# A change to a kernel

A Trainium2 kernel in raw Bass. Each change is traced through the code before it is run; then its result is given, and at the end why.

## The inputs

From the reference program:

~~~python
D_MODEL = 1024
BATCH = 1
SEQ = 256
DEPTH = 2
N_A = DEPTH // 2
N_B = DEPTH - N_A
PLE_DIM = 256
EPS = 1e-6
NEG = -1e30
BIG = 1e30
RET_HEADS = D_MODEL // 256
RET_QK_DIM = D_MODEL // RET_HEADS
RET_V_DIM = 2 * RET_QK_DIM
RET_QK_W = RET_HEADS * RET_QK_DIM
RET_V_W = RET_HEADS * RET_V_DIM
RET_CHUNK = 128
ROPE_BASE = 10000.0
NSA_DK = 128
NSA_DV = 128
NSA_W = 2 * D_MODEL
NSA_HEADS = NSA_W // NSA_DV
NSA_GROUPS = 4
NSA_HPG = NSA_HEADS // NSA_GROUPS
NSA_KV_W = NSA_GROUPS * NSA_DK
CMP_LEN = 32
CMP_STRIDE = 16
CMP_HIDDEN = 256
SEL_BLOCK = 64
N_SEL = 16
WIN = 512
Q_BLOCK = 128
DEPTH_2 = 1
CHUNK = 128
A_GROUPS = 8
A_GROUP_DIM = D_MODEL // A_GROUPS
A_WIDTH = A_GROUPS * A_GROUP_DIM
B_HEADS = 8
B_QK_DIM = 64
B_V_DIM = 2 * B_QK_DIM
B_QK_WIDTH = B_HEADS * 2 * B_QK_DIM
B_WIDTH = B_HEADS * B_V_DIM
ROPE_THETA = 10000.0
LN_EPS = 1e-5
RMS_EPS = 1e-5
DEEPNORM_ALPHA = (2 * DEPTH_2) ** 0.25
DEEPNORM_BETA = (8 * DEPTH_2) ** -0.25
IN_WIDTH = sum(IN_SIZES)
def setup_inputs(seed=0):
    out = dict(first_inputs(seed))
    for name, value in second_inputs(seed + 1).items():
        if name != "x":
            out[name + "_2"] = value
    return out
def setup_inputs(seed=0):
    import zlib
    import numpy as np
    out = dict(_drawn_inputs(seed))
    spreads = {}
    factors = {'ret_norm': 3.101,
     'ret_gn': 6.519,
     'kv_norm': 8.0,
     'cmp_pe_k': 8.0,
     'cmp_pe_v': 26.574,
     'nsa_norm': 8.0,
     'ple_norm': 24.772,
     'final_norm': 3.001,
     'a_ln_g_2': 8.0,
     'a_ln_b_2': 45.459,
     'a_b_s_2': 8.0,
     'b_lam_q1_2': 3.611,
     'b_lam_k1_2': 8.0,
     'b_lam_q2_2': 64.0,
     'b_lam_k2_2': 64.0,
     'b_subln_g_2': 31.88}
    for name, (base, spread) in spreads.items():
        noise = np.random.default_rng([zlib.crc32(name.encode()), seed]).standard_normal(out[name].shape)
        drawn = base * np.exp(spread * noise) if base else spread * noise
        out[name] = __import__('jax').numpy.asarray(drawn.astype(out[name].dtype))
    for name, factor in factors.items():
        out[name] = (out[name] * factor).astype(out[name].dtype)
    return out
~~~

## The kernel

This version passes the check below. Parts that the changes do not touch are left out, as marked.

~~~python
from contextlib import ExitStack
import numpy as np
import concourse.bass as bass
from concourse import mybir
F32 = mybir.dt.float32
F32R = mybir.dt.float32r
I32 = mybir.dt.int32
ALU = mybir.AluOpType
ACT = mybir.ActivationFunctionType
AX_X = mybir.AxisListType.X
P = 128
D = 1024
T = 256
MT = T // P
KD = D // P
# ... lines 16 to 21 left out
CMP_LEN, CMP_STRIDE, CMP_HID = 32, 16, 256
NCMP = (T - CMP_LEN) // CMP_STRIDE + 1
NBLK = NG * NCMP
# ... lines 25 to 40 left out
CH = 2048
MISC = 4
WARM = (4, 1)
HALF = 512
def shape_constants():
    f = np.float32
    part = np.arange(P)
    cols = {}
# ... lines 49 to 78 left out
class Plan:
# ... lines 80 to 89 left out
        self.blocks = {}
        self.opened = 0
    def block(self, name, chunks, orient, xt):
        self.blocks[name] = dict(chunks=chunks, orient=orient, xt=xt)
    def half(self, name, i, part, rows=False):
# ... lines 95 to 140 left out
    def raws(self):
# ... lines 142 to 144 left out
        at = 0
        for c, (_, _, ks, width, *_) in enumerate(self.chunks):
            if c < small:
                i, at = at // CH, at + len(ks) * width
# ... lines 149 to 196 left out
    for i, part in enumerate(["kc", "vc", "ks", "vs", "kw", "vw"]):
# ... lines 198 to 221 left out
def tensor_order(plan):
# ... lines 223 to 267 left out
    r("ks", [0])
    r("cmp_k", [0])
    r("ks", [1])
# ... lines 271 to 290 left out
    for g in range(NG):
# ... lines 292 to 295 left out
        for part in range(2):
            for hd in range(2 * part, 2 * part + 2):
                m("S", g, 1, hd)
                m("T", g, 1, hd)
            plan.half(fill[1][0], fill[1][1], part)
# ... lines 301 to 373 left out
    m("mT", 0)
    m("mT", 1)
    plan.half("wb1", 1, 1)
    r("wo0", [0])
    m("mT", 2)
    m("mT", 3)
    r("wo1", [0])
    for part in range(MT):
        plan.half("wo0", 1, part)
        plan.half("wo1", 1, part)
def xt_order():
# ... lines 385 to 397 left out
    o += [(n, j) for n in ("yaT", "obT", "mT") for j in range(4)]
    return {n: i for i, n in enumerate(o)}
def xt_needed(name, i, j):
# ... lines 401 to 412 left out
    if name in ("kc", "vc", "ks", "vs", "kw", "vw"):
# ... lines 414 to 426 left out
    if name.startswith("wo"):
        return ("mT", two)
    return ("norm", "fin", two)
def build(nc, w, consts, ret_consts, out):
    plan = Plan()
    weight_blocks(plan, w)
    tensor_order(plan)
    plan.slots(plan.chunk_no[("ks", 1)], plan.upto[("T", NG - 1, 1, HPG - 1)] + AHEAD)
# ... lines 435 to 437 left out
    with ExitStack() as ctx:
        def sb(name, shape, dt=F32):
            return ctx.enter_context(nc.sbuf_tensor(name, shape, dt))
        def sem(name):
            return ctx.enter_context(nc.semaphore(name))
        raw = [sb(f"raw{i}", [P, CH]) for i in range(RAW_SLOTS)]
        whi = [sb(f"whi{i}", [P, CH], F32R) for i in range(SPLIT_SLOTS)]
        wlo = [sb(f"wlo{i}", [P, CH], F32R) for i in range(SPLIT_SLOTS)]
        xhi = {s: sb(f"xhi{s}", [P, KD, T], F32R) for s in "ABC"}
        xlo = {s: sb(f"xlo{s}", [P, KD, T], F32R) for s in "ABC"}
        phi = sb("phi", [P, 2, T], F32R)
        plo = sb("plo", [P, 2, T], F32R)
        keysA_last = sb("keysA_last", [P, KEYS_A], F32R)
        h = sb("h", [P, MT, D])
# ... lines 452 to 454 left out
        head = sb("head", [P, P + KD])
        cbuf = sb("cbuf", [P, sum(const_w[k] for k in CONST_ORDER + list(COLUMNS))])
        cv, at = {"ident": head[:, 0:P], "ret": head[:, P:P + KD]}, 0
        for k in CONST_ORDER + list(COLUMNS):
            cv[k] = cbuf[:, at:at + const_w[k]]
            at += const_w[k]
        ident = cv["ident"]
        gains = sb("gains", [P, 2, D])
        gain = [gains[:, i] for i in range(2)]
        p_in = sb("p_in", [P, PLE // P, T])
# ... lines 465 to 471 stand in the diff
        ARENA = 15104
        arena = sb("arena", [P, ARENA])
        here = [0]
        regions = {}
        def carve(name, n, shape=None, start=None):
            a = here[0] if start is None else start
            here[0] = a + n
# ... lines 479 to 497 left out
        rc, at = {}, 0
        for k in RET_CONST_ORDER:
            rc[k] = rbuf[:, at:at + const_w[k]]
            at += const_w[k]
# ... lines 502 to 514 left out
        blk = [carve(f"blk{i}", CMP_LEN * NBLK) for i in range(2)]
# ... lines 516 to 518 left out
        for i, K in enumerate((P, T)):
# ... lines 520 to 523 left out
        keysA = [[(keysA7[:, 4 * lo + g] if 4 * lo + g < 7 else keysA_last[:]) for g in range(NG)] for lo in range(2)]
        keysB8 = wlo[SPLIT_SLOTS - 1][:].rearrange("p (g n) -> p g n", n=2 * P)
        keysB = [[keysB8[:, 4 * lo + g] for g in range(NG)] for lo in range(2)]
# ... lines 527 to 555 left out
        rot = sb("rot", [P, 2, MT, BQK // 2])
        posi = sb("posi", [P, MT], I32)
# ... lines 558 to 599 left out
        dve_step = sem("dve_step")
# ... lines 601 to 626 left out
        ob_copied = sem("ob_copied")
        normed_heads_ready = sem("normed_heads_ready")
        silu_zb_ready = sem("silu_zb_ready")
        gates_ready = sem("gates_ready")
        gates_used = sem("gates_used")
        merged_ready = sem("merged_ready")
        lam_ready = sem("lam_ready")
# ... lines 634 to 639 stand in the diff
        scaled = sem("scaled")
        branch_gates_ready = sem("branch_gates_ready")
        keys_hi_ready = sem("keys_hi_ready")
        keys_lo_ready = sem("keys_lo_ready")
        queries_hi_ready = sem("queries_hi_ready")
        vcmp_hi_ready = sem("vcmp_hi_ready")
        stack_zero = sem("stack_zero")
# ... lines 647 to 657 left out
        def bank(*name):
            return mps[(plan.misc_no[name] - shift) % MISC]
# ... lines 660 to 665 left out
            eng.wait_ge(misc_full[i % MISC], i // MISC + 1)
        def pair(name):
            return acc[plan.block_no[name] % 2]
        def block_wait(eng, name):
            eng.wait_ge(chunk_used, plan.done_at[name])
        nat_no = {n: i for i, n in enumerate(n for n in plan.block_no if plan.blocks[n]["orient"] == "nat")}
        def tile_wait(eng, name, m):
            if m == 0:
                eng.wait_ge(first_tile, nat_no[name] + 1)
            else:
                block_wait(eng, name)
        block_names, misc_names = list(plan.block_no), list(plan.misc_no)
        freed, roots_done = {}, {}
        def signal(semaphore):
            count = [0]
            def on(ins):
                count[0] += 1
                ins.then_inc(semaphore, 1)
                return semaphore, count[0]
            return on
        NORMS = ["ret", "ple0", "kv", "ple1", "fin"]
        ones = gains[:, 0, 0:P]
        def first_columns(k):
            at_ = k // 4 * T
            return bank("norm", "ret", k % 4)[:, at_:at_ + T]
# ... lines 691 to 696 left out
        def raw_part(c):
            i, at, _ = plan.raw[c]
            return raw[i][:, at:at + len(plan.chunks[c][2]) * plan.chunks[c][3]]
# ... lines 700 to 704 left out
        def _(sp):
            for m in range(MT):
                sp.dma_start(h[:, m], w["x"][0, m * P:m * P + P]).then_inc(x_in[m], 16)
            for c, (key, src, ks, width, *_) in enumerate(plan.chunks):
                if plan.raw_before[c] is not None:
                    sp.wait_ge(lo_done, plan.pieces_upto[plan.raw_before[c] + 1])
                n = len(ks) * width
# ... lines 712 to 725 left out
        def _(pool):
# ... lines 727 to 731 left out
            def load_gain(n):
                src, slot = broadcast[n]
                pool.dma_start(gain[slot], src.to_broadcast([P, D])).then_inc(gain_in[slot], 16)
# ... lines 735 to 756 left out
            for i, kv in enumerate("kv"):
# ... lines 758 to 765 left out
            for i, nm_ in enumerate(["b_lam_q1_2", "b_lam_k1_2", "b_lam_q2_2", "b_lam_k2_2"]):
# ... lines 767 to 786 left out
            for m in range(MT):
                rsqrt(ms[:, m:m + 1], rstd[:, m:m + 1], 1)
                if m == 0:
                    roots_done["out"] = pows[0]
                    pool.wait_ge(gain_in[0], 48)
                    for b in range(2):
                        pool.wait_ge(scaled, b + 1)
                        piece = h[:, 0, b * HALF:b * HALF + HALF]
                        nc.gpsimd.tensor_tensor(piece, piece, gain[0][:, b * HALF:b * HALF + HALF], ALU.add)\
                            .then_inc(first_rows_out, 1)
        @block.scalar
        def _(act):
            done = [0]
            xts = [0]
            def split_until(n):
                while done[0] < min(n, len(plan.chunks)):
# ... lines 803 to 806 left out
                    for piece in plan.pieces[c]:
                        nc.scalar.activation(whi[plan.slot[c]][:, piece], raw_part(c)[:, piece], ACT.Copy)\
# ... lines 809 to 820 left out
            def square(m, nb, piece=None):
                if piece is not None:
                    act.wait_ge(residual_piece, piece)
                if ssq_last:
                    act.wait_ge(*ssq_last.pop())
                ssq_last.append(ssq_on(nc.scalar.activation(
                    junk[:, 0:HALF], h[:, m, nb * HALF:nb * HALF + HALF], ACT.Square, scale=float(D) ** -0.5,
                    accum_out=ssq[:, m, nb:nb + 1])))
            def squares(first, nb):
                for m in range(MT):
                    square(m, nb, first + nb * MT + m + 1)
# ... lines 832 to 843 left out
            def norm_hi_pair(n, s, j):
                for k in (2 * j, 2 * j + 1):
                    ins = nc.scalar.activation(xhi[s][:, k], bank("norm", n, j)[:, (k % 2) * T:(k % 2) * T + T],
# ... lines 847 to 862 left out
            for m in range(MT):
                act.wait_ge(x_in[m], 16)
                for nb in range(2):
                    square(m, nb)
                split_until(len(FIRST_CUTS) + m)
            def y_hi(hd):
                act.wait_ge(const_in, 16)
                for j in range(2):
                    misc_wait(act, "onT", hd, j)
                    for f in range(2):
                        k = 4 * hd + 2 * j + f
                        ins = nc.scalar.activation(xhi["BC"[k // KD]][:, k % KD], bank("onT", hd, j)[:, f * T:f * T + T],
# ... lines 875 to 911 left out
            def ple_gate(n):
                act.wait_ge(root_done, roots_done[("ple0", "ple1", "fin")[n]])
                roots = (rstd, rstd, root_fin)[n]
                for i in range(2):
                    name = f"ple{n}_{i}"
                    split_until(plan.ahead(plan.upto[name], AHEAD if n else AHEAD - i))
                    for m in range(MT):
                        tile_wait(act, name, m)
# ... lines 920 to 943 left out
            def sparse_attention():
# ... lines 945 to 955 left out
                def hidden_T(i):
# ... lines 957 to 959 left out
                    else:
                        whole = bank("hidT", i)
# ... lines 962 to 1092 left out
            def second_block():
# ... lines 1094 to 1163 left out
                for st in plan.sched[start:]:
                    if st[0] == "chunk":
                        name, last = st[1], st[4]
# ... lines 1167 to 1194 left out
                for b in range(2):
                    piece = h[:, 0, b * HALF:b * HALF + HALF]
                    nc.scalar.activation(piece, piece, ACT.Copy, scale=rstd[:, 0:1]).then_inc(scaled, 1)
            second_block()
        @block.vector
        def _(dve):
# ... lines 1201 to 1206 left out
            def split_until(n):
                while done[0] < min(n, len(plan.chunks)):
                    c = done[0]
                    for i, piece in enumerate(plan.pieces[c]):
                        dve.wait_ge(hi_done, plan.pieces_upto[c] + i + 1)
                        nc.vector.tensor_tensor(wlo[plan.slot[c]][:, piece], raw_part(c)[:, piece],
                                                whi[plan.slot[c]][:, piece].bitcast(F32),
                                                ALU.subtract).then_inc(lo_done, 1)
                    done[0] += 1
            def link(ins):
                reached = step_on(ins)
                dve.wait_ge(*reached)
                return reached
# ... lines 1220 to 1267 left out
            def residual(names, n, s):
                for i, name in enumerate(names):
                    split_until(plan.ahead(plan.upto[name], AHEAD - i if n == "ple0" else AHEAD))
                    for m in range(MT):
                        tile_wait(dve, name, m)
                        piece = h[:, m, i * HALF:i * HALF + HALF]
# ... lines 1274 to 1279 left out
            def ple_add(n, norm):
                for i in range(2):
                    split_until(plan.ahead(plan.upto[f"ple{n}_{i}"], AHEAD - i if norm == "kv" else AHEAD))
                    dve.wait_ge(ple_emb_ready, 2 * n + 2 if n < 2 else 6)
                    for m in range(MT):
# ... lines 1285 to 1289 left out
                        piece = h[:, m, i * HALF:i * HALF + HALF]
# ... lines 1291 to 1389 left out
            def sparse_attention():
                blk_on, sc_on, pr_on, yg_on = (
                    signal(blocks_ready), signal(scores_done), signal(probs_ready), signal(group_gated_ready))
                def cmp_lo(i):
# ... lines 1394 to 1398 left out
                    for half in range(2):
                        x = cmp_x(half)
                        ins = nc.vector.tensor_tensor(x[:, :, SECOND:CMP_ROWS], b[:, 16 * half:16 * half + 16],
                                                      x[:, :, 0:NBLK].bitcast(F32), ALU.subtract)
                    xt_on(ins)
                def blocks(i, name):
                    before_block(name)
                    pe_rows = cv[("pe_k", "pe_v")[i]]
                    dst = blk[i].rearrange("p (l g n) -> p l g n", l=CMP_LEN, g=NG)
                    for b in range(2):
                        ps = pair(name)[b]
                        whole = ps[:]
                        win = bass.AP(whole.tensor, whole.offset,
                                      [whole.ap[0], (1, CMP_LEN), (T, 2), (CMP_STRIDE, NCMP)])
                        add = pe_rows.unsqueeze(2).unsqueeze(3).to_broadcast([P, CMP_LEN, 2, NCMP])
                        ins = nc.vector.tensor_tensor(dst[:, :, 2 * b:2 * b + 2, :], win, add, ALU.add)
                    freed[name] = blk_on(ins)
                key_lo_on = signal(keys_lo_ready)
                def keys_lo(name, at_, n):
                    dve.wait_ge(keys_hi_ready, n)
                    for b in range(2):
                        src = pair(name)[b][:].rearrange("p (a t) -> p a t", a=2)
                        two = slice(2 * b, 2 * b + 2)
                        if b == 0:
                            nc.vector.tensor_tensor(keysA7[:, 4:6, at_:at_ + P], src[:, :, 0:P],
                                                    keysA7[:, 0:2, at_:at_ + P].bitcast(F32), ALU.subtract)
                        else:
                            for g in (2, 3):
                                nc.vector.tensor_tensor(keysA[1][g][:, at_:at_ + P], src[:, g - 2, 0:P],
                                                        keysA[0][g][:, at_:at_ + P].bitcast(F32), ALU.subtract)
                        ins = nc.vector.tensor_tensor(keysB8[:, 4 + 2 * b:6 + 2 * b, at_:at_ + P], src[:, :, P:T],
                                                      keysB8[:, two, at_:at_ + P].bitcast(F32), ALU.subtract)
                    freed[name] = key_lo_on(ins)
                def keys_lo_cmp():
                    dve.wait_ge(keys_hi_ready, 3)
                    for g in range(NG):
                        ins = nc.vector.tensor_tensor(keysA[1][g][:, 2 * P:KEYS_A],
                                                      bank("kcmp")[:, g * NCMP:g * NCMP + KCMP],
                                                      keysA[0][g][:, 2 * P:KEYS_A].bitcast(F32), ALU.subtract)
                    freed[("kcmp",)] = key_lo_on(ins)
                q_lo_on = signal(queries_ready)
                def queries_lo(g):
                    name = f"nsa_q{g}"
                    dve.wait_ge(queries_hi_ready, g + 1)
                    for b in range(2):
                        ins = nc.vector.tensor_tensor(q_lo[:, 2 * b:2 * b + 2],
                                                      pair(name)[b][:].rearrange("p (a t) -> p a t", a=2),
                                                      q_hi[:, 2 * b:2 * b + 2].bitcast(F32), ALU.subtract)
                    freed[name] = q_lo_on(ins)
                def rows_lo(j, g, s):
# ... lines 1449 to 1452 left out
                    for k in range(k0, k0 + KD // 2):
                        to = slice(m * P, m * P + P)
                        ins = nc.vector.scalar_tensor_tensor(
                            out=xlo[s][:, k, to], in0=bank("norm", "kv", j)[:, (k - k0) * P:(k - k0) * P + P],
                            scalar=cv[g][:, k:k + 1], in1=xhi[s][:, k, to].bitcast(F32),
                            op0=ALU.mult, op1=ALU.subtract)
# ... lines 1459 to 1467 left out
                blocks(0, "kc")
                cmp_lo(0)
                blocks(1, "vc")
                for j in range(2):
                    rows_lo(j, "nsa", "C")
                split_until(plan.ahead(plan.upto["ks"]))
                keys_lo("ks", 0, 1)
# ... lines 1475 to 1486 left out
                freed[("vcmp",)] = signal(compressed_ready)(nc.vector.tensor_tensor(
                    vcmp[64:96], bank("vcmp")[64:96, :], PTc[64:96].bitcast(F32), ALU.subtract))
                before_misc("bgT")
                freed[("bgT",)] = link(nc.vector.tensor_copy(
                    bgate[:], bank("bgT")[:, 0:MT * 3 * NH].rearrange("p (m i) -> p m i", m=MT)))
                for m in range(MT):
                    cg = bgate[:, m].rearrange("p (h i) -> p h i", i=3)[:, :, 0]
                    link(nc.vector.tensor_scalar(cg, cg, cv["cmp_any"][:, m:m + 1], None, ALU.mult))
                def scores(g, qt, heads=range(HPG)):
                    K = T if qt else P
                    mask = cv["causal"][:, T - K:T].rearrange("p (b k) -> p b k", k=P)
                    for hd in heads:
# ... lines 1499 to 1502 left out
                        else:
                            misc_wait(dve, "S", g, qt, hd)
                            ps = bank("S", g, qt, hd).unsqueeze(1)
                        for a in range(2):
                            j = 3 * hd + 1 + a
                            sc_on(nc.vector.tensor_tensor_reduce(
                                out=prob[qt][:, hd, a, 0:K].rearrange("p (b k) -> p b k", k=P),
                                in0=ps[:, :, a * P:a * P + P], in1=mask,
                                scale=-NSA_SCALE, scalar=3e38, op0=ALU.add, op1=ALU.min,
                                accum_out=nmax[qt][:, j:j + 1]))
                        reached = sc_on(nc.vector.tensor_tensor_reduce(
                            out=probc[qt][:, hd, 0:NCMP], in0=ps[:, 0, 2 * P:2 * P + NCMP],
                            in1=cv["cmp_mask"][:, qt * NCMP:(qt + 1) * NCMP],
                            scale=-NSA_SCALE, scalar=3e38, op0=ALU.add, op1=ALU.min,
# ... lines 1517 to 1520 left out
                def weigh(g, qt):
                    K = T if qt else P
                    dve.wait_ge(exps_done, (g * MT + qt + 1) * HPG)
                    link(nc.vector.reciprocal(rsc[qt], lsum[qt]))
                    link(nc.vector.tensor_tensor(rsc[qt], rsc[qt], bgate[:, qt, 3 * HPG * g:3 * HPG * (g + 1)],
# ... lines 1526 to 1528 left out
                    link(nc.vector.tensor_tensor(pc, pc, r[:, :, 0:1].to_broadcast([P, HPG, NCMP]), ALU.mult))
                    for i in (0, 2):
                        ins = nc.vector.tensor_copy(pcs[qt][:, :, i, 0:NCMP].bitcast(F32R), pc)
                    link(ins)
                    nc.vector.tensor_tensor(pcs[qt][:, :, 1, 0:NCMP].bitcast(F32R), pc, pcs[qt][:, :, 0, 0:NCMP],
                                            ALU.subtract)
# ... lines 1535 to 1537 left out
                def gated_g(g, qt):
# ... lines 1539 to 1541 left out
                    reached = yg_on(nc.vector.tensor_tensor(
                        y, bank("PV", g, qt)[:].rearrange("p (h q) -> p h q", h=HPG), y, ALU.mult))
# ... lines 1544 to 1569 left out
            def second_block():
                signal_final, centred_on = signal(h_final), signal(centred)
# ... lines 1572 to 1583 left out
                for m in range(MT):
                    signal_final(nc.vector.scalar_tensor_tensor(out=h[:, m], in0=h[:, m], scalar=root_fin[:, m:m + 1],
                                                                in1=gain[0], op0=ALU.mult, op1=ALU.mult))
# ... lines 1587 to 1589 left out
                link(nc.vector.tensor_copy(pos_f, posi[:]))
                for m in range(MT):
                    link(nc.vector.tensor_scalar(turns[0][:, m], cv["inv_freq"], pos_f[:, m:m + 1], None, ALU.mult))
                big = 1.5 * 2.0 ** 23
                link(nc.vector.tensor_scalar(turns[1], turns[0], 1.0 / (2 * np.pi), big, ALU.mult, ALU.add))
                link(nc.vector.tensor_scalar(turns[1], turns[1], -big, None, ALU.add))
                c1, c2 = 6.28125, 507.0 / 2 ** 18
                for c in (c1, c2, 2 * np.pi - c1 - c2):
                    link(nc.vector.scalar_tensor_tensor(out=turns[0], in0=turns[1], scalar=-c, in1=turns[0],
                                                        op0=ALU.mult, op1=ALU.add))
                trig_on(nc.vector.tensor_scalar(turns[2], turns[0], 3.1415925, -3.1415925, ALU.min, ALU.max))
                dve.wait_ge(spatial_in, 16)
                up = cv["upper"].unsqueeze(1).to_broadcast([P, AG, P])
                wsT_on(nc.vector.tensor_tensor(wsT, wsT, up, ALU.mult))
                for nb in range(2):
                    split_until(plan.ahead(plan.upto[f"va{nb}"]))
                    dve.wait_ge(gelu_va_ready, nb + 1)
# ... lines 1607 to 1613 stand in the diff
                    link(nc.vector.scalar_tensor_tensor(out=va[:, m], in0=va[:, m], scalar=aggr[:, m, 0:1],
                                                        in1=gain[1], op0=ALU.subtract, op1=ALU.mult))
                dve.wait_ge(*asked)
                dve.wait_ge(gain_in[0], 32)
                for m in range(MT):
                    va_on(nc.vector.scalar_tensor_tensor(out=va[:, m], in0=va[:, m], scalar=rstd[:, m:m + 1],
                                                         in1=gain[0], op0=ALU.mult, op1=ALU.add))
                dve.wait_ge(lam_in, 64)
                for i in range(2):
                    link(nc.vector.tensor_tensor(lamv[:, 2 * i], lamv[:, 2 * i], lamv[:, 2 * i + 1], ALU.mult))
                    ins = nc.vector.tensor_reduce(lams[:, i:i + 1], lamv[:, 2 * i], AX_X, ALU.add)
                    if i == 0:
                        link(ins)
                    else:
                        lam_on(ins)
                link(nc.vector.tensor_scalar(sub_gain, cv["sub_ln"], 1.0 - LAM_INIT, None, ALU.mult))
                split_until(plan.ahead(plan.upto["ua1"]))
                dve.wait_ge(trig_done, 2)
                link(nc.vector.tensor_tensor(turns[3], turns[3], turns[3], ALU.mult))
                link(nc.vector.tensor_scalar(rot[:, 0], turns[3], -2.0, 1.0, ALU.mult, ALU.add))
                for m in range(MT):
                    link(nc.vector.tensor_scalar(rot[:, :, m], rot[:, :, m], root_fin[:, m:m + 1], None, ALU.mult))
                for j in range(4):
                    before_misc("sa", j)
                    dve.wait_ge(ua_za_ready, j // 2 + 1)
                    for gg in range(2):
                        g = 2 * j + gg
                        y = ua[:, :, g * P:g * P + P]
                        ins = nc.vector.scalar_tensor_tensor(
                            out=y, in0=bank("sa", j)[:, gg * T:gg * T + T].rearrange("p (n c) -> p n c", n=MT),
                            scalar=cv["a_bs"][:, g:g + 1], in1=y, op0=ALU.add, op1=ALU.mult)
                    freed[("sa", j)] = ys_on(ins)
                for j in range(4):
                    before_misc("yaT", j)
                    freed[("yaT", j)] = lo_of(("yaT", j), xlo["B"][:, 2 * j:2 * j + 2, :],
                                              bank("yaT", j).rearrange("p (k t) -> p k t", k=2),
                                              xhi["B"][:, 2 * j:2 * j + 2, :])
                for i in range(2):
                    for which in range(2):
                        name = ("qh", "kh")[which] + str(i)
                        before_block(name)
                        for m in range(MT):
                            cosb = rot[:, 0, m].unsqueeze(1).to_broadcast([P, 16, BQK // 2])
                            sinb = rot[:, 1, m].unsqueeze(1).to_broadcast([P, 16, BQK // 2])
                            ps = pair(name)[m][:].rearrange("p (a b) -> p a b", b=BQK // 2)
                            nc.vector.tensor_tensor(turn1.rearrange("p (a b) -> p a b", b=BQK // 2), ps, cosb,
                                                    ALU.mult)
                            freed[name] = link(nc.vector.tensor_tensor(
# ... lines 1662 to 1665 left out
                            nc.vector.tensor_tensor(dst[:, :, 0], t1[:, :, 0], t2[:, :, 1], ALU.subtract)
                            dve.wait_ge(*qk_on(nc.vector.tensor_tensor(dst[:, :, 1], t1[:, :, 1], t2[:, :, 0],
                                                                       ALU.add)))
                dve.wait_ge(lam_done, 1)
                link(nc.vector.tensor_tensor(lams[:, 4:5], lams[:, 3:4], lams[:, 2:3], ALU.subtract))
                link(nc.vector.tensor_scalar(lams[:, 4:5], lams[:, 4:5], -LAM_INIT, None, ALU.add))
                def scores(hd, mp):
                    before_misc("D", hd, mp)
                    ps = bank("D", hd, mp)
                    for qt in range(2):
                        K = (qt + 1) * P
                        j = 2 * mp + qt
                        reached = d_on(nc.vector.tensor_tensor_reduce(
                            out=scores_of(hd, mp, qt), in0=ps[:, qt * P:qt * P + K], in1=cv["causal"][:, T - K:T],
                            scale=-B_SCALE, scalar=3e38, op0=ALU.add, op1=ALU.min,
                            accum_out=nm[hd % 2][:, j:j + 1]))
                    freed[("D", hd, mp)] = reached
                def combine(hd):
                    r = rl[hd % 2]
                    dve.wait_ge(diff_exps_done, hd + 1)
                    link(nc.vector.reciprocal(r, ls[hd % 2]))
                    link(nc.vector.tensor_scalar(r[:, 2:4], r[:, 2:4], lams[:, 4:5], None, ALU.mult))
                    for qt in range(2):
                        p0, p1 = scores_of(hd, 0, qt), scores_of(hd, 1, qt)
                        link(nc.vector.tensor_scalar(p1, p1, r[:, 2 + qt:3 + qt], None, ALU.mult))
                        ins = nc.vector.scalar_tensor_tensor(out=p0, in0=p0, scalar=r[:, qt:qt + 1], in1=p1,
                                                             op0=ALU.mult, op1=ALU.add)
                        link(ins) if qt == 0 else a_on(ins)
# ... lines 1694 to 1700 left out
                start = [i for i, st in enumerate(plan.sched) if st == ("misc", ("D", 0, 0))][0]
                for st in plan.sched[start:]:
                    if st[0] == "chunk":
                        name, last = st[1], st[4]
                        if not last or st[5:6] == (0,):
                            continue
                        if name[:2] == "wa":
                            g = gate_ready(name)
                            before_block(name)
                            cols = slice(int(name[2]) * HALF, int(name[2]) * HALF + HALF)
                            for m in range(MT):
                                ins = nc.vector.tensor_tensor(merged[:, m, cols], g[:, m * HALF:m * HALF + HALF],
                                                              pair(name)[m][:], ALU.mult)
                            freed[name] = gtu_on(ins)
                        elif name[:2] == "wb":
                            g = gate_ready(name)
                            cols = slice(int(name[2]) * HALF, int(name[2]) * HALF + HALF)
                            for m in range(MT):
                                tile_wait(dve, name, m)
                                gb = g[:, m * HALF:m * HALF + HALF]
                                freed[name] = link(nc.vector.tensor_tensor(gb, gb, pair(name)[m][:], ALU.mult))
                                m_on(nc.vector.tensor_tensor(merged[:, m, cols], merged[:, m, cols], gb, ALU.add))
                        continue
# ... lines 1724 to 1729 left out
                    elif kind == "ob":
                        split_until(plan.ahead(plan.upto[st[1]]))
                        dve.wait_ge(ob_copied, j + 1)
                        ps = bank("ob", j)
                        link(nc.vector.tensor_tensor(ps[:], ps[:], ob, ALU.mult))
                        freed[("ob", j)] = link(nc.vector.tensor_reduce(
                            ms4, ps[:].rearrange("p (a v) -> p a v", a=4), AX_X, ALU.add))
                        dve.wait_ge(*ask_pow(nc.vector.tensor_scalar(ms4, ms4, 1.0 / BV, EPS2, ALU.mult, ALU.add)))
# ... lines 1738 to 1745 left out
                    elif kind == "obT":
                        before_misc("obT", j)
                        two = slice(2 * j, 2 * j + 2)
# ... lines 1749 to 1751 left out
                        freed[("obT", j)] = xt_on(nc.vector.scalar_tensor_tensor(
                            out=xlo["C"][:, two, :], in0=bank("obT", j).rearrange("p (k t) -> p k t", k=2),
                            scalar=sub_gain, in1=xhi["C"][:, two, :].bitcast(F32), op0=ALU.mult, op1=ALU.subtract))
                    elif kind == "mT":
                        before_misc("mT", j)
                        freed[("mT", j)] = lo_of(("mT", j), xlo["B"][:, 2 * j:2 * j + 2, :],
                                                 bank("mT", j).rearrange("p (k t) -> p k t", k=2),
                                                 xhi["B"][:, 2 * j:2 * j + 2, :])
                def scaled_rows(m, b):
                    piece = h[:, m, b * HALF:b * HALF + HALF]
                    out_on(nc.vector.scalar_tensor_tensor(
                        out=piece, in0=piece, scalar=rstd[:, m:m + 1], in1=gain[0][:, b * HALF:b * HALF + HALF],
                        op0=ALU.mult, op1=ALU.add))
                split_until(len(plan.chunks))
# ... lines 1766 to 1780 stand in the diff
                for b in range(2):
                    scaled_rows(1, b)
            second_block()
        @block.tensor
        def _(pe):
            def operand(blk, k, m0, m1):
                s = blk["xt"]
                if s == "P":
                    return phi[:, k, m0:m1], plo[:, k, m0:m1]
                if len(s) == 2:
                    s, k = s[k // KD], k % KD
                return xhi[s][:, k, m0:m1], xlo[s][:, k, m0:m1]
            def chunk(name, i, first, last, part=None, rows=False):
                blk = plan.blocks[name]
                key, _, ks, width, off, cols, _ = blk["chunks"][i]
                c = plan.chunk_no[key]
                b = plan.block_no[name]
                if first and b >= 2:
                    pe.wait_ge(*freed[block_names[b - 2]])
                pe.wait_ge(lo_done, plan.pieces_upto[c] + 1)
                second_piece = len(ks) // 2 if len(plan.pieces[c]) == 2 else None
                n = len(ks) * width
                hi = whi[plan.slot[c]][:, 0:n].rearrange("p (k n) -> p k n", n=width)
# ... lines 1804 to 1809 stand in the diff
                            continue
                        o = ps[m][:, 0:cols]
                        if rows:
                            pe.wait_ge(operand_ready, xt_no["rows", m, i] + 1)
                            first = i == 0
                        for j, k in enumerate(ks):
                            if j == second_piece:
                                pe.wait_ge(lo_done, plan.pieces_upto[c + 1])
                            if m == 0 and not rows:
                                pe.wait_ge(operand_ready, xt_no[xt_needed(name, i, j)] + 1)
                            xh, xl = operand(blk, k, m * P, m * P + P)
                            nc.tensor.matmul(o, xh, hi[:, j, off:off + cols], start=first and j == 0, stop=False)
                            nc.tensor.matmul(o, xh, lo[:, j, off:off + cols], start=False, stop=False)
                            ins = nc.tensor.matmul(o, xl, hi[:, j, off:off + cols], start=False, stop=last and j == len(ks) - 1)
                        if last or m:
# ... lines 1825 to 1827 left out
                for j, k in enumerate(ks):
                    if part is not None and j // 2 != part:
                        continue
                    if j == second_piece:
                        pe.wait_ge(lo_done, plan.pieces_upto[c + 1])
                    if xt_needed(name, i, j) != needed:
                        needed = xt_needed(name, i, j)
                        pe.wait_ge(operand_ready, xt_no[needed] + 1)
                    start, stop = first and j == 0, last and j == len(ks) - 1
                    if blk["orient"] == "nat":
                        for m in range(MT):
                            xh, xl = operand(blk, k, m * P, m * P + P)
                            o = ps[m][:, 0:cols]
                            nc.tensor.matmul(o, xh, hi[:, j, off:off + cols], start=start, stop=False)
                            nc.tensor.matmul(o, xh, lo[:, j, off:off + cols], start=False, stop=False)
                            ins = nc.tensor.matmul(o, xl, hi[:, j, off:off + cols], start=False, stop=stop)
                    elif blk["orient"] == "tr":
                        xh, xl = operand(blk, k, 0, T)
                        for f in range(4):
                            o = ps[f // 2][:, (f % 2) * T:(f % 2) * T + T]
                            wh, wl = hi[:, j, f * P:f * P + P], lo[:, j, f * P:f * P + P]
                            s0 = start and f % 2 == 0
                            nc.tensor.matmul(o, wh, xh, start=s0, stop=False, skip_group_check=True)
                            nc.tensor.matmul(o, wh, xl, start=False, stop=False, skip_group_check=True)
                            ins = nc.tensor.matmul(o, wl, xh, start=False, stop=stop, skip_group_check=True)
                    elif blk["orient"] == "gate":
                        xh, xl = operand(blk, k, 0, T)
                        o = ps[0][0:cols, 0:T]
                        nc.tensor.matmul(o, hi[:, j], xh, start=start, stop=False)
                        nc.tensor.matmul(o, hi[:, j], xl, start=False, stop=False)
                        ins = nc.tensor.matmul(o, lo[:, j], xh, start=False, stop=stop)
                    else:
                        x = cmp_x(k // 16)[:, k % 16, 0:CMP_ROWS]
                        o = ps[0][0:CMP_ROWS, 0:CMP_HID]
                        nc.tensor.matmul(o, x, hi[:, j, :], start=start, stop=False)
                        ins = nc.tensor.matmul(o, x, lo[:, j, :], start=False, stop=stop)
                if part != 0:
                    ins.then_inc(chunk_used, 1)
            def transposes(dst, srcs):
                for i, (s, n) in enumerate(srcs):
                    ins = nc.tensor.transpose(dst[:, i * P:i * P + P], s, ident)
                return ins
            def misc(name):
                kind = name[0]
                ps = bank(*name)
# ... lines 1873 to 1875 left out
                if kind == "norm":
                    j = name[2]
                    if name[1] == "ret":
                        if j == 0:
                            pe.wait_ge(head_in, 16)
                            for m, ks in ((0, (0, 4, 1, 5, 2)), (1, (0, 4)), (0, (6, 3, 7)), (1, (1, 5, 2, 6, 3, 7))):
                                pe.wait_ge(x_in[m], 16)
                                for k in ks:
# ... lines 1884 to 1946 left out
                elif kind == "S":
# ... lines 1948 to 1950 left out
                    qs = slice(qt * P, qt * P + P)
# ... lines 1952 to 1996 left out
                elif kind in ("yaT", "mT"):
# ... lines 1998 to 2012 left out
                elif kind == "D":
# ... lines 2014 to 2017 left out
                    for qt in range(2):
                        for mp in range(2):
                            rows = slice(mp * BQK, mp * BQK + BQK)
                            ins = nc.tensor.matmul(bank("D", hd, mp)[:, qt * P:qt * P + (qt + 1) * P],
# ... lines 2022 to 2062 left out
def kernel(**inputs):
# ... lines 2064 to 2080 left out
    cols = {"ple0": ple_norm[0], "kv": inputs["kv_norm"], "nsa": inputs["nsa_norm"],
# ... lines 2082 to 2096 left out
~~~

## The check

Each version is built for the chip and then run in the instruction-level simulator with its race detector on. The run must end, and the outputs must be finite and agree with the reference within bounds. A version can fail by a data race, a semaphore race, a deadlock, NaN or inf, wrong values, a read of memory that it has not written, or a refusal by the build. The simulator fills memory that was never written with NaN and refuses most reads of bytes that still belong to an earlier tile.

## Change 1, to the kernel above

~~~diff
--- before.py
+++ after.py
@@ -465,7 +465,7 @@
         ssq = sb("ssq", [P, MT, 2])
         ms = sb("ms", [P, MT])
         rstd = sb("rstd", [P, MT])
-        stat = sb("stat", [P, 2, MT, 6])
+        stat = sb("stat", [P, 4, MT, 6])
         aggr = sb("aggr", [P, MT, 2])
         small = sb("small", [P, 160])
         neg_half = sb("neg_half", [P, 4])
@@ -634,6 +634,7 @@
         lam_done = sem("lam_done")
         first_rows_out = sem("first_rows_out")
         rows_out = sem("rows_out")
+        last_quarter = sem("last_quarter")
         power_set = sem("power_set")
         hid_zero = sem("hid_zero")
         centred = sem("centred")
@@ -1607,7 +1608,7 @@
                     for m in range(MT):
                         link(nc.vector.bn_stats(stat[:, nb, m], va[:, m, nb * HALF:nb * HALF + HALF]))
                 for m in range(MT):
-                    link(nc.vector.bn_aggr(aggr[:, m], stat[:, :, m, :]))
+                    link(nc.vector.bn_aggr(aggr[:, m], stat[:, 0:2, m, :]))
                 asked = ask_pow(nc.vector.tensor_scalar(ms[:], aggr[:, :, 1], EPS2, None, ALU.add))
                 dve.wait_ge(gain_in[1], 16)
                 for m in range(MT):
@@ -1766,15 +1767,27 @@
                 for m in range(MT):
                     for nb in range(2):
                         name = f"wo{nb}"
-                        tile_wait(dve, name, m)
-                        piece = h[:, m, nb * HALF:nb * HALF + HALF]
-                        freed[name] = link(nc.vector.tensor_tensor(piece, piece, pair(name)[m][:], ALU.add))
-                        link(nc.vector.bn_stats(stat[:, nb, m], piece))
+                        whole = m == 0 or nb == 0
+                        if whole:
+                            tile_wait(dve, name, m)
+                        for q in (2 * nb, 2 * nb + 1):
+                            if not whole:
+                                dve.wait_ge(last_quarter, q - 1)
+                            if q % 2 == 0 or not whole:
+                                n = HALF if whole else T
+                                piece = h[:, m, q * T:q * T + n]
+                                freed[name] = link(nc.vector.tensor_tensor(
+                                    piece, piece, pair(name)[m][:, (q % 2) * T:(q % 2) * T + n], ALU.add))
+                            link(nc.vector.bn_stats(stat[:, q, m], h[:, m, q * T:q * T + T]))
                     link(nc.vector.bn_aggr(aggr[:, m], stat[:, :, m, :]))
                     asked = ask_pow(nc.vector.tensor_scalar(ms[:, m:m + 1], aggr[:, m, 1:2], EPS2, None, ALU.add))
                     dve.wait_ge(gain_in[1], 32)
-                    centred_on(nc.vector.scalar_tensor_tensor(out=h[:, m], in0=h[:, m], scalar=aggr[:, m, 0:1],
-                                                              in1=gain[1], op0=ALU.subtract, op1=ALU.mult))
+                    for b in range(2):
+                        cols = slice(b * HALF, b * HALF + HALF)
+                        ins = nc.vector.scalar_tensor_tensor(out=h[:, m, cols], in0=h[:, m, cols],
+                                                             scalar=aggr[:, m, 0:1], in1=gain[1][:, cols],
+                                                             op0=ALU.subtract, op1=ALU.mult)
+                    centred_on(ins)
                 dve.wait_ge(centred, MT)
                 dve.wait_ge(*asked)
                 dve.wait_ge(gain_in[0], 48)
@@ -1804,6 +1817,18 @@
                 lo = wlo[plan.slot[c]][:, 0:n].rearrange("p (k n) -> p k n", n=width)
                 ps = acc[b % 2]
                 ins = None
+                if name == "wo1" and last and part == 1:
+                    for q in range(2):
+                        o, at = ps[1][:, q * T:q * T + T], q * T
+                        for j, k in enumerate(ks):
+                            xh, xl = operand(blk, k, P, T)
+                            stop = j == len(ks) - 1
+                            nc.tensor.matmul(o, xh, hi[:, j, at:at + T], start=False, stop=False, skip_group_check=True)
+                            nc.tensor.matmul(o, xh, lo[:, j, at:at + T], start=False, stop=False, skip_group_check=True)
+                            ins = nc.tensor.matmul(o, xl, hi[:, j, at:at + T], start=False, stop=stop,
+                                                   skip_group_check=True)
+                        ins.then_inc(last_quarter, 1)
+                    return
                 if blk["orient"] == "nat" and (last or rows):
                     for m in range(MT):
                         if part not in (None, m):
~~~

### Trace

1. The diff, hunk by hunk.
 - `stat` grows from `[P, 2, MT, 6]` to `[P, 4, MT, 6]`.
 - A semaphore `last_quarter` is added.
 - The `va` aggregation reads `stat[:, 0:2, m, :]`.
 - The final DVE loop takes bn_stats per 256 columns. For m=1, nb=1 it waits on `last_quarter` in place of `tile_wait`, and adds per 256 columns. The centring is split into two halves of 512.
 - In `chunk`, PE gets a branch for `wo1`, last, part 1. It writes `ps[1]` in two column halves, increments `last_quarter` after each, and returns.

2. Size and layout of `stat`. Fp32 bytes per partition go from 2·2·6·4 = 96 to 192. That is 96 bytes of growth, and the full total cannot be formed from the printed lines. In the `va` part only indices nb = 0, 1 are written and only `0:2` is read, so no unwritten quarter enters. In the final part, m=0 writes q = 0, 1 (nb=0) and 2, 3 (nb=1) before `bn_aggr(... stat[:, :, m, :])`. m=1 does the same, all at m's own index. Every record covers 256 elements, so the counts are equal. This is sound.

3. DVE column arithmetic.
 - m=0, nb=0: `whole` is true. q=0 gives n=512, piece `h[:, 0, 0:512]`, PSUM `0:512`, stats on 0:256. q=1 does no add and takes stats on 256:512.
 - m=0, nb=1: q=2 gives piece 512:1024 and PSUM `0:512`; q=3 takes stats only.
 - m=1, nb=0: the same shape as the first.
 - m=1, nb=1: `whole` is false. q=2 waits for `last_quarter` ≥ 1, piece 512:768, PSUM 0:256. q=3 waits for ≥ 2, piece 768:1024, PSUM 256:512.
 Each add and each bn_stats goes through `link`, whose `dve.wait_ge(*reached)` orders the same-engine read after write. All 1024 columns are added once.

4. Does the split centring lose a completion? Two writes are issued, and only the second goes to `centred_on(ins)`. The count stays MT = 2. The two touch disjoint halves and neither reads the other's output. The Trainium skill (PSUM page) gives VectorE's queue as strict FIFO. The second instruction is on the same queue behind the first, so its increment covers the pair. Operands `gain[1][:, cols]` and `h[:, m, cols]` are both SBUF fp32 and 512 wide. Nothing wrong here.

5. The early `return` removes an increment of `chunk_used` for the last half of `wo1`. Is anyone left waiting? The printed consumer was `tile_wait(dve, "wo1", 1)`, that is `block_wait`, and the new code skips it for that tile. `first_tile` is raised for m=0 in part 0, which does not enter the branch. `tile_wait(dve, "wo0", 1)` needs `wo0` part 1, issued before `wo1` part 1 by `for part in range(MT)`. No later block follows in the order. ACT's lines near the end are partly left out; the printed ones wait on no `chunk_used`. No hang is visible.

6. Waits the new branch lacks: the second-piece `lo_done` and `operand_ready`. `wo1` chunk 1 part 0 ran earlier on the same PE queue through the old loop. With m == 0 it waited for `pieces_upto[c + 1]` at `second_piece` and for every `xt_needed` of its ks. PE's sequencer has therefore already passed those values. The mT operands are prepared over the full T, as in `xhi["B"][:, 2 * j:2 * j + 2, :]`, so columns P:T are there.

7. Weight columns: the branch uses `at:at + T` without `off`. The `wo1` block definition is left out. CH = 2048 with four ks per chunk matches width 512 with off 0, and nothing printed contradicts it.

8. Accumulation. `r("wo1", [0])` runs chunk 0 with `start=first and j == 0` over `ps[1][:, 0:512]`, clearing the bank's bits and then setting them. The branch uses `start=False` throughout, so both halves add to the partial sum and neither clears the other. Each half gets 4 ks times 3 matmuls, the same terms as before. The values are right.

9. Who touches the bank while DVE reads it? `ps[1]` holds 512 fp32 columns on 128 partitions, 2048 bytes, exactly one bank. PE's timeline:
 - q=0: 12 matmuls into columns 0:256, the last raising `last_quarter` to 1.
 - q=1: 12 matmuls into columns 256:512, issued with no wait between, the last raising it to 2.
 DVE's timeline:
 - `dve.wait_ge(last_quarter, 1)`, then `tensor_tensor(piece, piece, pair("wo1")[1][:, 0:256], ALU.add)`.
 Bytes are disjoint: DVE reads 0:1024 and PE writes 1024:2048. The bank and all four quadrants are the same.

10. Could something hold PE back? The q loop contains only matmuls and `ins.then_inc(last_quarter, 1)`; there is no `pe.wait_ge`. Could DVE arrive late enough? Its only wait for this read is the value 1, which comes before the second twelve matmuls. If DVE has finished m=0 and the earlier columns, it reads during them. A late DVE might miss the overlap, but nothing orders it. The Trainium skill's PSUM page states that a TensorE write and a VectorE read in the same bank and quadrant at once raise `PSUM_COLLISION` even with disjoint columns, and that guarding must be by bank and quadrant, not address.

11. Did the old form have this exposure? There the m=0 tile lies in `ps[0]` and the m=1 tile in `ps[1]`, different banks. DVE reads `ps[1]` only after the `chunk_used` count that ends the whole block. The change removes exactly that wait. The q=3 read waits for 2, after which PE writes nothing more there, so only the q=2 read is exposed.

12. Semaphore view: `last_quarter` is raised only by PE's two ordered matmuls and waited on at 1 and 2. No ambiguity.

13. Weighing. Arithmetic, stats shape, operand waits and counts all hold. The one fault is the q=2 read of `ps[1]` beside the unordered q=1 writes into the same bank, which the check counts among data races. It is likely to be met, since DVE waits for precisely the moment when PE starts the other half. The remaining doubt is whether the detector works by bank or by byte, since the bytes are disjoint; by bytes alone the version would pass. The forecast is a PSUM bank conflict between TensorE and VectorE.

Verdict before the run: it fails with a data race (chance of passing: 40 in 100).

### Result

The version failed with a data race.

~~~text
PsumBankConflict: PSUM bank conflict (core 0): DVE READ(acc01) and the earlier PE WRITE(acc01) both use PSUM bank 1, partitions 0-31, and nothing orders them: the earlier instruction is PE instruction #4742 and engine DVE is only synchronized with PE instructions through #4730.
Prior Instruction I-9389 :  PE Matmult out=[dt.float32@acc01_set+256:[[512, 128], [1, 256]]] in=[dt.float32r@whi3_set+1792:[[2048, 128], [1, 256]], dt.float32r@xloB_set+1920:[[2048, 128], [1, 128]]] start_tensor_calc=False stop_tensor_calc=True tile_size=(128, 128) tile_position=(0, 0)  update:S[last_quarter]++1
Current Instruction I-3451 : DVE TensorTensor wait:S[last_quarter]>=1 out=[dt.float32@h_set+1536:[[2048, 128], [1, 256]]] in=[dt.float32@h_set+1536:[[2048, 128], [1, 256]], dt.float32@acc01_set:[[512, 128], [1, 256]]] op=AluOpType.add  update:S[dve_step]++1
~~~

## Trying a fix

Steps 9 and 10 found this: I-3451 reads `acc01` at `last_quarter` 1, while PE #4742 (I-9389) writes its columns from 256; DVE is synchronized only through #4730. The second quarter needs its own bank from chunk 0 onward. `bank("mT", 0)` is already consumed, so overlap survives.

~~~diff
--- before.py
+++ after.py
@@ -1778,5 +1778,6 @@
                                 piece = h[:, m, q * T:q * T + n]
                                 freed[name] = link(nc.vector.tensor_tensor(
-                                    piece, piece, pair(name)[m][:, (q % 2) * T:(q % 2) * T + n], ALU.add))
+                                    piece, piece, (pair(name)[m] if whole or q == 2 else bank("mT", 0))[:, 0:n],
+                                    ALU.add))
                             link(nc.vector.bn_stats(stat[:, q, m], h[:, m, q * T:q * T + T]))
                     link(nc.vector.bn_aggr(aggr[:, m], stat[:, :, m, :]))
@@ -1820,5 +1821,5 @@
                 if name == "wo1" and last and part == 1:
                     for q in range(2):
-                        o, at = ps[1][:, q * T:q * T + T], q * T
+                        o, at = (bank("mT", 0) if q else ps[1])[:, 0:T], q * T
                         for j, k in enumerate(ks):
                             xh, xl = operand(blk, k, P, T)
@@ -1863,8 +1864,11 @@
                         for m in range(MT):
                             xh, xl = operand(blk, k, m * P, m * P + P)
-                            o = ps[m][:, 0:cols]
-                            nc.tensor.matmul(o, xh, hi[:, j, off:off + cols], start=start, stop=False)
-                            nc.tensor.matmul(o, xh, lo[:, j, off:off + cols], start=False, stop=False)
-                            ins = nc.tensor.matmul(o, xl, hi[:, j, off:off + cols], start=False, stop=stop)
+                            outs = [(ps[m][:, 0:cols], off, cols)]
+                            if name == "wo1" and m == 1:
+                                outs = [(ps[1][:, 0:T], off, T), (bank("mT", 0)[:, 0:T], off + T, T)]
+                            for o, at, n_ in outs:
+                                nc.tensor.matmul(o, xh, hi[:, j, at:at + n_], start=start, stop=False)
+                                nc.tensor.matmul(o, xh, lo[:, j, at:at + n_], start=False, stop=False)
+                                ins = nc.tensor.matmul(o, xl, hi[:, j, at:at + n_], start=False, stop=stop)
                     elif blk["orient"] == "tr":
                         xh, xl = operand(blk, k, 0, T)
~~~

The q=2 read and second-quarter writes now use different banks, and the q=3 read waits for 2. Both chunks accumulate in matching places, each bank cleared once by its own `start`. The `mT` wait before chunk 0 likely proves the old bank contents consumed, and no later misc block is printed. Counts and allocations stay. Left-out bank mapping, chunk 0 dispatch or another race remain the risks. Chance of passing: 82 in 100.

The patched version stopped with an error in the simulator.

~~~text
RuntimeError: Attempt to read from psum tensor acc01 but that data is in the middle of an accumulation group. 
~~~

### A second try, on top of the first

The first try's bank split removed the reported conflict, but its patch fell short: the run now stops because a read of `acc01` finds an open accumulation group. Chunk 0 opens `wo1`'s groups for rows 128 to 255 with ordinary matmuls, `start=True` at j = 0, one over `ps[1][:, 0:T]` and one over the `mT` bank. The final branch of change 1 continues them with `skip_group_check=True` on every matmul, the one carrying `stop=True` included. Likely the skipped check leaves the opened group unclosed, so the q=2 add is refused. The flag was there for two column halves of one bank. Now each bank holds one group with the same 256 columns in both chunks, so the three matmuls can take part in the ordinary group bookkeeping, in both banks.

~~~diff
--- before.py
+++ after.py
@@ -1825,8 +1825,7 @@
                             xh, xl = operand(blk, k, P, T)
                             stop = j == len(ks) - 1
-                            nc.tensor.matmul(o, xh, hi[:, j, at:at + T], start=False, stop=False, skip_group_check=True)
-                            nc.tensor.matmul(o, xh, lo[:, j, at:at + T], start=False, stop=False, skip_group_check=True)
-                            ins = nc.tensor.matmul(o, xl, hi[:, j, at:at + T], start=False, stop=stop,
-                                                   skip_group_check=True)
+                            nc.tensor.matmul(o, xh, hi[:, j, at:at + T], start=False, stop=False)
+                            nc.tensor.matmul(o, xh, lo[:, j, at:at + T], start=False, stop=False)
+                            ins = nc.tensor.matmul(o, xl, hi[:, j, at:at + T], start=False, stop=stop)
                         ins.then_inc(last_quarter, 1)
                     return
~~~

Each group now opens in chunk 0 and closes at the last matmul of its q pass, over identical columns, before `last_quarter` rises. The q=2 and q=3 adds therefore meet closed groups, in separate banks. No count or allocation changes. The remaining risk is that chunk 0 takes a left-out path with other columns, or that the `mT` bank is used elsewhere; neither is printed, so passing is likely. Chance of passing: 84 in 100.

The patched version passed the check.

The run confirms that the conflict and the open-group refusal are both gone and the values agree; the patched version was not run on a chip. The patch cures the fault: DVE can still add the first quarter while PE computes the second. It gives up no part of the change. It takes the idle bank of `mT` 0, and in chunk 0 of `wo1` the three 512-column matmuls per k for rows 128 to 255 become six of 256 columns. That ACT and DVE had finished with that bank rests partly on left-out lines, and there is no wait of its own for it.

## Why change 1 failed

The deciding rule stands in the message and in the Trainium skill's PSUM page: access is guarded by bank and 32-partition quadrant, not by address. In the passing kernel `tile_wait(dve, name, m)` held the m=1 read until the whole block was done.

The second error has a rule of the check behind it: PSUM data that is in the middle of an accumulation group opened by ordinary matmuls may not be read. A group opened by ordinary matmuls was not closed by a `stop=True` that carried `skip_group_check=True`; with the flag gone, the read was accepted. This is bookkeeping of the simulator: by the same page, `last_mm` has no observable effect on hardware, and a synchronised read of a partial sum is allowed.

A chip would be harmed by the first fault when the accesses overlap: the PSUM page gives `PSUM_COLLISION`, with wrong data for the reader, at disjoint columns too. Not run on a chip.

The trace in hindsight. The forecast was right. Steps 9 and 10 decided it, and they hold. The doubt in step 13, whether the detector works by bank or by byte, is settled: it goes by bank and partitions. Step 13 called the q=2 read the one fault; the first try's run then met the open group, which the trace had not considered when step 8 passed the accumulation. The sums of step 8 are not contradicted. Step 7 rested on a left-out block definition; the message supports it in part, since `whi3_set+1792` is 3 × 512 + 256, which means j=3 and width 512. The branch's address does not contain `off`, so the message does not show it directly; but the passing kernel adds 512 columns of this block per tile, and a width of 512 then leaves only `off` 0. Step 5 leaned on left-out increments of `chunk_used` and `first_tile`. The failing version stopped at the conflict, so its no-hang finding was first borne out by the patched version, which keeps the early `return` and ran to the end.

To carry over. When a change lets an engine read part of a PSUM accumulation before the whole is finished, check whether PE still writes other columns of the same bank and quadrant after the awaited increment with nothing ordering those writes after the read, since disjoint columns do not separate them. For the simulator, check also that the accumulation group being read is closed by a matmul that takes part in the same group check as the one that opened it.
